# A change to a kernel

A Trainium2 kernel in Tile. Each change is traced through the code before it is run; then its result is given, and at the end why.

## The inputs

From the reference program:

~~~python
D_MODEL = 2048
BATCH = 1
SEQ = 256
DEPTH = 1
DEC_BATCH = 8
DEC_SEQ = 8
PAST_LEN = 2048
PAGE_SIZE = 128
MIX_WIDTH = D_MODEL
S5_WIDTH = MIX_WIDTH // 2
S5_GROUP = 16
S5_GROUPS = S5_WIDTH // S5_GROUP
S5_STATE = 64
HGRN_WIDTH = MIX_WIDTH - S5_WIDTH
HGRN_DK = 128
HGRN_DV = 128
HGRN_HEADS = HGRN_WIDTH // HGRN_DK
HGRN_CHUNK = 64
D_FF = 128 * ((8 * D_MODEL // 3 + 127) // 128)
IN_WIDTH = S5_WIDTH + 4 * HGRN_WIDTH
EPS = 1e-6
S5_DT_MIN = 1e-3
S5_DT_MAX = 1e-1
kernel_name = 'hymba_s5_hgrn2_macaron_decode_step'
_drawn_inputs = setup_inputs
def setup_inputs(seed: int = 0) -> dict:
    key = jax.random.key(seed)
    ks = jax.random.split(key, 32)
    f32 = jnp.float32
    nrm = lambda k, shape, s: jax.random.normal(k, shape, f32) * s
    G, N, Cg = S5_GROUPS, S5_STATE, S5_GROUP
    lam_im = (jnp.pi * jnp.arange(N, dtype=f32))[None, None, :] + nrm(ks[20], (DEPTH, G, N), 0.01)
    return {
        'x_prompt': nrm(ks[0], (BATCH, SEQ, D_MODEL), 1.0),
        'x_sample': nrm(ks[1], (DEC_BATCH, DEC_SEQ, D_MODEL), 1.0),
        'state_s5_re': nrm(ks[2], (DEPTH, DEC_BATCH, G, N), 0.3),
        'state_s5_im': nrm(ks[3], (DEPTH, DEC_BATCH, G, N), 0.3),
        'state_hgrn': nrm(ks[4], (DEPTH, DEC_BATCH, HGRN_HEADS, HGRN_DK, HGRN_DV), 0.5),
        'norm_pre': 1.0 + nrm(ks[5], (DEPTH, 3, D_MODEL), 0.02),
        'norm_post': 1.0 + nrm(ks[6], (DEPTH, 3, D_MODEL), 0.02),
        'ffn1_w_gate': nrm(ks[7], (DEPTH, D_MODEL, D_FF), D_MODEL ** -0.5),
        'ffn1_w_up': nrm(ks[8], (DEPTH, D_MODEL, D_FF), D_MODEL ** -0.5),
        'ffn1_w_down': nrm(ks[9], (DEPTH, D_FF, D_MODEL), D_FF ** -0.5),
        'ffn2_w_gate': nrm(ks[10], (DEPTH, D_MODEL, D_FF), D_MODEL ** -0.5),
        'ffn2_w_up': nrm(ks[11], (DEPTH, D_MODEL, D_FF), D_MODEL ** -0.5),
        'ffn2_w_down': nrm(ks[12], (DEPTH, D_FF, D_MODEL), D_FF ** -0.5),
        'w_in': nrm(ks[13], (DEPTH, D_MODEL, IN_WIDTH), D_MODEL ** -0.5),
        'w_out': nrm(ks[14], (DEPTH, MIX_WIDTH, D_MODEL), MIX_WIDTH ** -0.5),
        's5_lam_re': -0.5 + nrm(ks[15], (DEPTH, G, N), 0.01),
        's5_lam_im': lam_im,
        's5_log_dt': jax.random.uniform(ks[16], (DEPTH, G), f32,
                                        math.log(S5_DT_MIN), math.log(S5_DT_MAX)),
        's5_b_re': nrm(ks[17], (DEPTH, G, N, Cg), (2 * Cg) ** -0.5),
        's5_b_im': nrm(ks[18], (DEPTH, G, N, Cg), (2 * Cg) ** -0.5),
        's5_c_re': nrm(ks[19], (DEPTH, G, Cg, N), N ** -0.5),
        's5_c_im': nrm(ks[21], (DEPTH, G, Cg, N), N ** -0.5),
        's5_d': nrm(ks[22], (DEPTH, S5_WIDTH), 1.0),
        's5_w_glu': nrm(ks[23], (DEPTH, S5_WIDTH, S5_WIDTH), S5_WIDTH ** -0.5),
        's5_b_glu': nrm(ks[24], (DEPTH, S5_WIDTH), 0.01),
        'hgrn_lb': nrm(ks[25], (DEPTH, HGRN_WIDTH), 0.1),
        'hgrn_norm': 1.0 + nrm(ks[26], (DEPTH, HGRN_WIDTH), 0.02),
    }
def setup_inputs(seed=0):
    import zlib
    import numpy as np
    out = dict(_drawn_inputs(seed))
    spreads = {}
    factors = {'norm_post': 2.949, 's5_lam_re': 4.365, 's5_b_glu': 8.0, 'hgrn_norm': 4.708}
    for name, (base, spread) in spreads.items():
        noise = np.random.default_rng([zlib.crc32(name.encode()), seed]).standard_normal(out[name].shape)
        drawn = base * np.exp(spread * noise) if base else spread * noise
        out[name] = __import__('jax').numpy.asarray(drawn.astype(out[name].dtype))
    for name, factor in factors.items():
        out[name] = (out[name] * factor).astype(out[name].dtype)
    return out
~~~

## The kernel

This version passes the check below. Parts that the changes do not touch are left out, as marked.

~~~python
import numpy as np
import concourse.bass as bass
from concourse import mybir
F32 = mybir.dt.float32
F32R = mybir.dt.float32r
I32 = mybir.dt.int32
AF = mybir.ActivationFunctionType
OP = mybir.AluOpType
D = 2048
KC = D // 128
T = 320
TP = 256
TS = T - TP
DFF = 5504
FB = DFF // 128
GROUPS = [8, 8, 8, 8, 3, 8]
WIDE = 3
EPS = 1e-6
HALF = 1024
LEAD = 3
RAW = 2
PAIR = 2
HOLD = 8
FILL = 3
WARM_BETWEEN = 4
WARM = 7
BYPE = 9
BLK = 80
KEYS = 4
LAG = 2
WAIT = 5
TAKE = 2
NH = 8
G = 64
NJ = 40
LEVELS = (1, 2, 4, 8, 16, 32, 64)
MAGIC = 12582912.0
PI = 3.14159265358979323846
def plan():
    units = []
    def wide(blocks):
        tiles = [(w, k, c, key, k == 0, k == KC - 1, ("xg", k)) for k in range(KC) for (w, c, key) in blocks]
        for i in range(0, len(tiles), 16):
            units.append(tiles[i:i + 16])
    def full(w, c, key):
        units.append([(w, k, c, key, k == 0, k == KC - 1, ("xg", k)) for k in range(KC)])
# ... lines 47 to 49 left out
        def down(gi):
            f0, nf = starts[gi], GROUPS[gi]
            per = 2 if nf > 4 else 4
            for j in range(0, KC, per):
                units.append([(dn, f0 + f, j + b, ("d", n, gi, j + b), f == 0, f == nf - 1, ("hid", n, f0 + f))
                              for b in range(per) for f in range(nf)])
# ... lines 56 to 67 left out
        for hd in range(NH):
            for part in (2, 1, 3, 4):
                full(*z(8 * part + hd))
        def half(w, r0, n, key, rhs):
            for j in range(0, n, 2):
                order = [(b, k) for b in range(2) for k in range(8)]
                if j == 0:
                    order.sort(key=lambda p: p[1])
                units.append([(w, r0 + k, j + b, (key, j + b), k == 0, k == 7, (rhs, k)) for b, k in order])
# ... lines 77 to 83 left out
def pack_weights(units, weights):
    parts = []
    for tiles in units:
        a = np.empty((128, len(tiles), 128), np.float32)
        for i, (w, r, c, *_) in enumerate(tiles):
            a[:, i] = weights[w][128 * r:128 * r + 128, 128 * c:128 * c + 128]
        parts.append(a.reshape(-1))
    return np.concatenate(parts)
class Build:
# ... lines 93 to 105 left out
        self.after = []
        self.late = []
    def blk(self, dt=F32, name="b"):
        return self.pblk.tile([128, T], dt, tag="blk", name=name)
    def psum(self, name="ps"):
        return self.pps.tile([128, 512], F32, tag="ps", name=name)
    def run(self, ctx):
        tc = self.tc
        pool = lambda name, **k: ctx.enter_context(tc.tile_pool(name=name, **k))
# ... lines 115 to 119 left out
        self.pone = pool("one", bufs=1)
        self.ptwo = pool("two", bufs=2)
# ... lines 122 to 126 left out
    def setup(self):
        nc, a = self.nc, self.a
        c = self.pconst
        self.vecs = c.tile([128, 120], F32, name="vecs")
# ... lines 131 to 133 left out
        self.d_s5 = c.tile([16, G], F32, name="d_s5")
        self.b_glu = lambda k: self.vecs[:, 96 + k:97 + k]
        self.g_head = lambda k: self.vecs[:, 112 + k:113 + k]
        self.cst = c.tile([128, 400], F32, name="cst")
        self.ident = self.cst[:, 0:128]
# ... lines 139 to 143 left out
        self.eps = c.tile([128, 1], F32, name="eps")
        nc.vector.memset(self.eps, EPS)
        self.dummy = c.tile([128, 1], F32, name="dummy")
        self.one = c.tile([128, 1], F32, name="one")
# ... lines 148 to 152 left out
        self.masks = c.tile([128, 8 * 128 + 4], I32, name="masks")
        self.att = [c.tile([128, 448], F32, name=f"att{i}") for i in range(2)]
# ... lines 155 to 157 left out
        self.keys = [c.tile([128, T], F32, name=f"keys{i}") for i in range(KEYS)]
# ... lines 159 to 161 left out
        self.hsp = [a["x"], self.pdram.tile([128, KC, T], F32, name="hsp1"),
                    self.pdram.tile([128, KC, T], F32, name="hsp2")]
        self.side.append(self.mixer_consts())
        self.side.append(self.s5_build())
    def keep_warm(self, n, x):
        ps = self.psum()[:, :160]
        for _ in range(n):
            self.nc.tensor.matmul(ps, x[:, 0:128], x[:, 0:160], start=True, stop=True)
    def mixer_consts(self):
# ... lines 171 to 175 left out
        e = c.tile([128, 8], F32, name="lbe")
        p = c.tile([128, 8], F32, name="lbp")
        self.lb = c.tile([128, 8], F32, name="lb")
        self.oml = c.tile([128, 8], F32, name="oml")
# ... lines 180 to 189 left out
        for tiles in self.units:
# ... lines 191 to 232 left out
    def step(self):
        self.side = [g for g in self.side if next(g, "end") != "end"]
        self.behind = [g for g in self.behind if next(g, "end") != "end"]
    def load(self, u, pieces=1):
        u["raw"] = self.praw.tile([128, 2 * HALF], F32, tag="raw", name="raw")
        w = self.a["w"]
        n = u["n"]
        m = n // pieces
        for o in range(0, n, m):
            self.nc.sync.dma_start(u["raw"][:, o:o + m],
                                   bass.AP(tensor=w.tensor, offset=w.offset + u["off"] + o, ap=[[n, 128], [1, m]]))
    def cast_next(self, pieces=1):
        if self.split_at >= len(self.halves):
            return
        m = self.split_at
        u, o, tiles = self.halves[m]
        for j in range(m, min(m + 2 * RAW - 1, len(self.halves))):
            if self.halves[j][0]["raw"] is None:
                self.load(self.halves[j][0])
        n = len(tiles) * 128
        wh = self.pw.tile([128, HALF], F32R, tag="wh", name="wh")
        wl = self.pw.tile([128, HALF], F32R, tag="wl", name="wl")
        for p in range(0, n, n // pieces):
            q = slice(p, p + n // pieces)
            raw = u["raw"][:, o + q.start:o + q.stop]
            self.nc.scalar.activation(wh[:, q], raw, AF.Copy)
            self.todo.append((wl[:, q], raw, wh[:, q].bitcast(F32)))
        self.halves[m] = (u, o, tiles, wh, wl)
        self.split_at += 1
    def split_next(self):
        for wl, raw, wh in self.todo:
            self.nc.vector.tensor_tensor(wl, raw, wh, op=OP.subtract)
        self.todo = []
    def multiply(self, i):
        nc = self.nc
        u, o, tiles, wh, wl = self.halves[i]
        done = []
        for j, (w, r, c, key, first, last, rhs) in enumerate(tiles):
# ... lines 271 to 274 left out
            h, l = wh[:, 128 * j:128 * j + 128], wl[:, 128 * j:128 * j + 128]
            nc.tensor.matmul(ps, h, xh, start=first, stop=False)
            nc.tensor.matmul(ps, h, xl, start=False, stop=False)
            nc.tensor.matmul(ps, l, xh, start=False, stop=last)
            if last:
                done.append(key)
# ... lines 281 to 290 left out
        self.after = []
    def flush(self):
        for _, hl, x, hh in self.late:
            self.nc.vector.tensor_tensor(hl, x, hh.bitcast(F32), op=OP.subtract)
        self.late = []
    def get_rhs(self, key):
        if key[0] == "xg":
            self.more_xg(key[1] + 2)
            return self.xg[key[1]]
        while key not in self.rhs:
            assert self.side, key
            self.step()
        if any(key == late[0] for late in self.late):
            self.flush()
        return self.rhs[key]
    def split_act(self, key, x):
        nc = self.nc
        hh = self.blk(F32R, name="hh")
        hl = self.blk(F32R, name="hl")
        nc.scalar.activation(hh, x, AF.Copy)
        self.late.append((key, hl, x, hh))
        self.rhs[key] = (hh, hl)
    def rsqrt(self, ps, name):
        return self.rsqrt_end(ps, self.rsqrt_begin(ps), name)
    def rsqrt_begin(self, ps):
        y = self.blk(name="y")
        self.nc.scalar.activation(y, ps, AF.Abs_reciprocal_sqrt, bias=self.eps)
        return y
    def rsqrt_end(self, ps, y, name):
        nc = self.nc
        t = self.blk(name="t")
        r = self.blk(name=name)
        nc.vector.scalar_tensor_tensor(t, ps, EPS, y, op0=OP.add, op1=OP.mult)
        nc.vector.scalar_tensor_tensor(t, t, -0.5, y, op0=OP.mult, op1=OP.mult)
        nc.vector.scalar_tensor_tensor(r, t, 1.5, y, op0=OP.add, op1=OP.mult)
        return r
    def square_sum(self, st, src, k):
        nc = self.nc
        st["sq"] = self.blk(name="sq")
        nc.scalar.activation(st["sq"], src, AF.Square)
        if k == 0:
            st["ss"] = st["sq"]
        elif k < KC - 1:
            nc.vector.tensor_tensor(st["ss"], st["ss"], st["sq"], op=OP.add)
    def mean_square(self, st, between=lambda: None):
        ps = self.psum()[:, :T]
        self.nc.tensor.matmul(ps, self.mean_d, st["ss"], start=True, stop=False)
        between()
        self.nc.tensor.matmul(ps, self.mean_d, st["sq"], start=False, stop=True)
        return ps
    def load_h(self, n):
        self.h = [self.blk(name="h") for _ in range(KC)]
        for k in range(KC):
            self.nc.sync.dma_start(self.h[k], self.hsp[n][:, k])
    def prenorm_begin(self, n, r_post=None):
        self.xg = {}
        self.pre = dict(n=n, r_post=r_post)
        self.r = None
        self.xg_at = -1
        self.more_xg(2 if n > 0 else -1)
    def more_xg(self, k):
        while self.xg_at <= min(k, KC - 1):
            self.make_xg(self.xg_at)
            self.xg_at += 1
    def make_xg(self, k):
# ... lines 356 to 366 left out
        if k >= 0:
# ... lines 368 to 371 left out
            nc.vector.scalar_tensor_tensor(xl, self.h[k], self.gpre(n, k), xh.bitcast(F32), op0=OP.mult,
                                           op1=OP.subtract)
            self.xg[k] = (xh, xl)
        if new:
            if n > 0:
                nc.sync.dma_start(self.hsp[n][:, k + 1], h)
            self.xg[k + 1] = self.blk(F32R, name="xh")
            nc.scalar.activation(self.xg[k + 1], self.h[k + 1], AF.Identity, scale=self.gpre(n, k + 1))
    def prenorm_r(self):
        if self.r is None:
            self.r = self.rsqrt(self.mean_square(self.pre), "r")
        return self.r
    def fill_rest(self):
        while self.fill:
            self.fill.pop(0)()
            yield
    def accumulate(self, ps, j, first, last, n):
        nc = self.nc
        if first:
            if j == 0:
                self.acc = self.pbig.tile([128, KC, T], F32, tag="big", name="acc")
            nc.scalar.activation(self.acc[:, j], ps, AF.Copy)
            return
        nc.vector.tensor_tensor(self.acc[:, j], self.acc[:, j], ps, op=OP.add)
        if not last:
            return
        if j == 0:
            self.post = {}
# ... lines 400 to 402 left out
        if j < KC - 1:
            return
        self.rhs = {}
        assert len(self.fill) == (HOLD, 4, 0)[n]
        ms = self.mean_square(self.post, self.fill.pop(0) if self.fill else lambda: None)
        y = self.rsqrt_begin(ms)
        for f in self.fill[:FILL]:
# ... lines 410 to 415 left out
        if n < 2:
            self.prenorm_begin(n + 1, r_post=self.rsqrt_end(ms, y, "ra"))
            return
        sums = []
        def residual(k):
            if k < BYPE:
                sums.append(self.psum()[:, :T])
                nc.tensor.matmul(sums[k], self.ident, self.h[k], start=True, stop=False)
        for k in range(7):
            residual(k)
        r = self.rsqrt_end(ms, y, "ra")
        for k in range(KC):
            t, h = self.blk(name="t"), self.h[k]
            nc.vector.scalar_tensor_tensor(t, self.acc[:, k], self.gpost(n, k), r, op0=OP.mult, op1=OP.mult)
            if k < BYPE:
                nc.tensor.matmul(sums[k], self.ident, t, start=False, stop=True)
                nc.scalar.activation(h, sums[k], AF.Copy)
                if k == 6:
                    for j in range(7, BYPE):
                        residual(j)
            else:
                nc.vector.tensor_tensor(h, h, t, op=OP.add)
            nc.sync.dma_start(self.a["y"][:, k], h)
    def out_g(self, ps, n, f):
        nc = self.nc
        r = self.prenorm_r()
        t = self.blk(name="g")
        nc.vector.tensor_tensor(t, ps, r, op=OP.mult)
        nc.scalar.activation(t, t, AF.Silu)
        self.gate[f] = t
    def out_u(self, ps, n, f):
        nc = self.nc
        r = self.prenorm_r()
        u = self.blk(name="u")
        nc.vector.tensor_tensor(u, ps, r, op=OP.mult)
        def gated():
            nc.vector.tensor_tensor(u, u, self.gate.pop(f), op=OP.mult)
            self.split_act(("hid", n, f), u)
        self.after.append(gated)
    def out_d(self, ps, n, gi, j):
        self.accumulate(ps, j, gi == 0, gi == len(GROUPS) - 1, 0 if n == 1 else 2)
    def exp(self, y, x, n):
        nc = self.nc
# ... lines 459 to 461 left out
        nc.vector.tensor_scalar(t, r, 1.4426950408889634, MAGIC, op0=OP.mult, op1=OP.add)
        nc.vector.tensor_scalar(q, t, MAGIC, None, op0=OP.subtract)
        nc.vector.tensor_scalar(t.bitcast(I32), q, 127.0, 8388608.0, op0=OP.add, op1=OP.mult)
        yield
# ... lines 466 to 475 left out
    def sine(self, y, full, fine, rough, ph, n, mag):
# ... lines 477 to 479 left out
        nc.vector.tensor_scalar(k, t, MAGIC, None, op0=OP.add)
        nc.vector.tensor_scalar(k, k, MAGIC, None, op0=OP.subtract)
        yield
        nc.vector.scalar_tensor_tensor(t, k, -6.28125, fine, op0=OP.mult, op1=OP.add)
# ... lines 484 to 492 left out
    def s5_build(self):
        nc, a = self.nc, self.a
        self.md_in = self.pdram.tile([128, G // 2, 128], F32, name="md_in")
        self.md_c = self.pdram.tile([128, G, 64], F32, name="md_c")
        self.md_t = self.pdram.tile([128, G // 2, 64], F32, name="md_t")
        self.kd = self.pdram.tile([16, G, 64], F32, name="kd")
        tt, ts, stt = nc.vector.tensor_tensor, nc.vector.tensor_scalar, nc.vector.scalar_tensor_tensor
# ... lines 500 to 504 left out
        yield
        nc.sync.dma_start(self.md_t, zero[:, None, :64].to_broadcast([128, G // 2, 64]))
        lr, li, dt = par[:, 0:64], par[:, 64:128], par[:, 128:192]
        yield from pause(3)
# ... lines 509 to 511 left out
        tt(x1, lr, dt, op=OP.mult)
        tt(ang, li, dt, op=OP.mult)
        ahr = self.blk(F32R, name="ahr")
        nc.scalar.activation(ahr[:, :64], ang, AF.Copy)
        ah = ahr[:, :64].bitcast(F32)
        yield
        tt(al, ang, ah, op=OP.subtract)
        yield
        n = 5 * G
        v = lambda t: t[:, :n].rearrange("p (g m) -> p g m", m=5)
        by = lambda t: t[:, :, None].to_broadcast([128, G, 5])
        mt = self.mtab[:, None, :].to_broadcast([128, G, 5])
        e, full, fine, rough, p1, p2 = (self.blk(name="pt") for _ in range(6))
        tt(v(e), by(x1), mt, op=OP.mult)
        tt(v(full), by(ang), mt, op=OP.mult)
        yield
        tt(v(fine), by(ah), mt, op=OP.mult)
        tt(v(rough), by(al), mt, op=OP.mult)
# ... lines 530 to 535 left out
        at = self.blk(name="at")
        ar, ai = at[:, 0:64], at[:, 64:128]
        self.power = {}
        for m in (1, 4, 8, 16, 32):
# ... lines 540 to 545 left out
            if m > 1:
                pt = self.pconst.tile([128, 128], F32, name=f"a{m}")
                out = self.power[m] = (pt[:, 0:64], pt[:, 64:128])
            else:
                out = (ar, ai)
            for y, ph in zip(out, (2, 3)):
# ... lines 552 to 557 left out
        t1 = zu[:, 0:64]
        ts(ar, ar, 1.0, None, op0=OP.subtract)
        tt(den, lr, lr, op=OP.mult)
        tt(t0, li, li, op=OP.mult)
        tt(den, den, t0, op=OP.add)
        nc.vector.reciprocal(den, den)
        yield
        tt(zr, ar, lr, op=OP.mult)
        tt(t0, ai, li, op=OP.mult)
        tt(zr, zr, t0, op=OP.add)
        tt(zr, zr, den, op=OP.mult)
        yield
        tt(zi, ai, lr, op=OP.mult)
        tt(t1, ar, li, op=OP.mult)
        tt(zi, zi, t1, op=OP.subtract)
        tt(zi, zi, den, op=OP.mult)
        yield
        def make(quad, gl, b1, b2, bs, cr, ci):
# ... lines 576 to 578 left out
            for out, n, x1_, x2_ in ((pb, 4, b1, b2), (ca, 5, cr, ci)):
                o, tmp = four(out, n), four(self.blk(name="tmp"), n)
                x = lambda t: v(t)[:, gl:gl + 4, None, :].to_broadcast([128, 4, n, 16])
                p = lambda t: t[:, 4 * quad:4 * quad + 4, 0:n, None].to_broadcast([128, 4, n, 16])
                tt(tmp, x(x1_), p(p1), op=OP.mult)
                tt(o, x(x2_), p(p2), op=OP.mult)
# ... lines 585 to 591 left out
            def products():
                t.append(self.psum())
                for g in range(2):
                    nc.tensor.transpose(t[0][:, 128 * g:128 * g + 128], pb[:, 128 * g:128 * g + 128], self.ident)
                for g in range(4):
                    nc.tensor.matmul(t[0][0:16, 256 + 64 * g:320 + 64 * g], bs[:, 16 * (gl + g):16 * (gl + g) + 16],
                                     ca4[:, g, 0:4, :].rearrange("p m c -> p (m c)"), start=True, stop=True)
            def take():
                t.extend([self.blk(name="bc"), self.blk(name="kt")])
                nc.scalar.activation(t[1][:, :256], t[0][:, :256], AF.Copy)
                nc.scalar.activation(t[2][0:16, :256], t[0][0:16, 256:512], AF.Copy)
            if quad < G // 4 - HOLD:
                products()
                yield from pause(2)
                take()
            else:
                self.fill.append(lambda: (products(), take()))
                while not t:
                    yield
            bc, kt = t[1:]
            yield
            for g in range(4):
                d = kt[0:16, 64 * g:64 * g + 16]
                stt(d, self.ident[0:16, 0:16], self.d_s5[:, 4 * quad + g:4 * quad + g + 1], d, op0=OP.mult, op1=OP.add)
            yield from pause(2)
            nc.sync.dma_start(self.md_in[:, 2 * quad:2 * quad + 2, :].rearrange("p g n -> p (g n)"), bc[:, :256])
            nc.sync.dma_start(self.kd[:, 4 * quad:4 * quad + 4, :].rearrange("c g n -> c (g n)"), kt[0:16, :256])
            self.quads += 1
        self.quads = 0
        for q in range(4):
# ... lines 622 to 626 left out
            yield from pause(4)
            z = lambda t: t[:, g0:g0 + 16, None].to_broadcast([128, 16, 16])
            tt(v(b1), v(br), z(zr), op=OP.mult)
            tt(v(tm), v(bi), z(zi), op=OP.mult)
            tt(v(b1), v(b1), v(tm), op=OP.subtract)
            yield
            tt(v(b2), v(bi), z(zr), op=OP.mult)
            tt(v(tm), v(br), z(zi), op=OP.mult)
            tt(v(b2), v(b2), v(tm), op=OP.add)
            yield
            nc.scalar.activation(bs[0:64, :256], b1[0:64, :256], AF.Copy)
            nc.scalar.activation(bs[64:128, :256], b2[64:128, :256], AF.Copy)
            for t in (cr, ci):
                ts(t[:, :256], t[:, :256], self.sign, None, op0=OP.mult)
            yield
            for j in range(4):
                self.side.append(make(4 * q + j, 4 * j, b1, b2, bs, cr, ci))
                yield from pause(PAIR)
        while not self.scanning:
            yield
        kd = self.kd.rearrange("c (pair par) n -> c par pair n", par=2)
# ... lines 648 to 652 left out
    def out_z(self, ps, c):
# ... lines 654 to 657 left out
        if part == 0:
# ... lines 659 to 663 left out
            self.u[i] = t
            return
        if part == 2:
            self.heads[i] = {}
            self.side.append(self.head(i))
        nc.vector.tensor_tensor(t, ps, r, op=OP.mult)
# ... lines 670 to 674 left out
    def s5(self):
        nc, a = self.nc, self.a
        tt = nc.vector.tensor_tensor
        du = self.pdram.tile([8, 128, T], F32, name="du")
        big = self.pbig.tile([128, 2, NJ, G], F32, tag="big", name="vs")
        S, V = big[:, 0], big[:, 1]
        U = self.pone.tile([128, G // 2, 2 * NJ], F32, name="U")
        first, mout = {}, {}
        m_in = lambda b: S.rearrange("p j g -> p (j g)")[:, 512 * (b % 4):512 * (b % 4) + 512]
        def load_in(b):
            nc.sync.dma_start(m_in(b), self.md_in[:, 4 * b:4 * b + 4, :].rearrange("p g n -> p (g n)"))
        def load_out(b):
            m = mout[b] = [self.blk(name="mo")[:, :256] for _ in range(3)]
            for i in range(2):
                nc.sync.dma_start(m[i], self.md_c[:, 8 * b + 4 * i:8 * b + 4 * i + 4, :].rearrange("p g n -> p (g n)"))
            nc.sync.dma_start(m[2], self.md_t[:, 4 * b:4 * b + 4, :].rearrange("p g n -> p (g n)"))
        def gather(b0):
            for b in range(b0, b0 + 4):
                nc.sync.dma_start(du[b], self.u.pop(b))
            yield
            src = du[b0:b0 + 4].rearrange("b (g par c) t -> c par (b g) t", par=2, c=16)
            for k in range(4):
                for par in range(2):
                    r = 64 * par + 16 * (3 - k)
                    nc.sync.dma_start(U[r:r + 16, 4 * b0:4 * b0 + 16, :], src[:, par, :, 80 * k:80 * k + 80])
        def take_in(b, ps):
            x = first[b] = self.blk(name="vf")
            for par in range(2):
                src = ps[par][:, :T].rearrange("p (g e i) -> p g e i", e=2, i=NJ)
                nc.scalar.activation(x.rearrange("p (g par i) -> p g par i", par=2, i=NJ)[:, :, par], src[:, :, 0], AF.Copy)
                nc.scalar.activation(V[:, :, 8 * b + par:8 * b + 8:2].rearrange("p i g -> p g i"), src[:, :, 1], AF.Copy)
        def block(t, b):
            return t[:, :, 8 * b:8 * b + 8].rearrange("p i g -> p g i")
        def inputs(b0):
            for b in range(b0, b0 + 4):
                ps = [self.psum() for _ in range(2)]
                for g in range(4):
                    for par in range(2):
                        h = slice(64 * par, 64 * par + 64)
                        nc.tensor.matmul(ps[par][:, 80 * g:80 * g + 80], m_in(b)[h, 128 * g:128 * g + 128],
                                         U[h, 4 * b + g, :], start=True, stop=True)
                if b + 4 < 8:
                    load_in(b + 4)
# ... lines 718 to 723 left out
        def blockwise(b, out, state):
            x = first[b].rearrange("p (g i) -> p g i", i=NJ)
            x, v = (x, out) if state is None else (state, x)
            w = self.blk(name="w5").rearrange("p (g i) -> p g i", i=NJ)
            ar, ai = (t[:, 8 * b:8 * b + 8, None].to_broadcast([128, 8, NJ]) for t in self.power[4])
            recur(out, x, v, w, ar, ai)
        def recur(out, x, v, w, ar, ai):
            lo, hi = slice(0, 64), slice(64, 128)
            tt(w[lo], x[hi], ai[hi], op=OP.mult)
            tt(w[hi], x[lo], ai[lo], op=OP.mult)
            tt(w, w, v, op=OP.add)
            tt(out, x, ar, op=OP.mult)
            tt(out, out, w, op=OP.add)
        def advance(m, out, x, v, w, n):
            recur(out, x, v, w, *(t[:, None, :].to_broadcast([128, n, G]) for t in self.power[m]))
        def tmp(n):
            return self.blk(name="w5")[:, :n * G].rearrange("p (j g) -> p j g", g=G)
        while len(self.u) < 4:
            yield
# ... lines 743 to 746 left out
        yield from inputs(0)
        while 7 not in self.u:
            yield
        yield
# ... lines 751 to 754 left out
        assert self.quads == G // 4
        self.scanning = True
        nc.gpsimd.memset(S[:, 0, :], 0.0)
        nc.sync.dma_start(S[:, 32:40, :], a["s5_0"])
# ... lines 759 to 764 left out
        fin = self.pone.tile([128, 1, G], F32, name="fin")
        for j in range(8):
            advance(32, S[:, 4 * j + 4:4 * j + 5] if j < 7 else fin, S[:, 4 * j:4 * j + 1], V[:, 4 * j + 3:4 * j + 4],
                    tmp(1), 1)
            yield
# ... lines 770 to 781 left out
        dy = self.pdram.tile([4, G, 16, 2 * NJ], F32, name="dy")
# ... lines 783 to 788 left out
        for b in range(8):
# ... lines 790 to 795 left out
            for g in range(4):
                for par in range(2):
                    h = slice(64 * par, 64 * par + 64)
                    nc.tensor.matmul(o(g, par), mt[h, 64 * g:64 * g + 64], U[h, 4 * b + g, :], start=True, stop=False)
                for par in range(2):
                    i = 2 * g + par
                    nc.tensor.matmul(o(g, par), (c0, c1)[i // 4][:, 64 * (i % 4):64 * (i % 4) + 64],
                                     big[:, :, :, 8 * b + i], start=False, stop=True)
            if b + 2 < 8:
                load_out(b + 2)
            self.side.append(self.s5_take(b, ps, U, dy))
            del first[b]
    def s5_take(self, b, ps, U, dy):
        yield
        self.nc.scalar.activation(U[:, 4 * b:4 * b + 4, :].rearrange("p g j -> p (g j)"), ps[:, :T], AF.Copy)
        if b % 4 == 3:
            self.side.append(self.s5_scatter(b - 3, U, dy))
# ... lines 813 to 823 left out
            y[b] = self.blk(name="ys")
            nc.sync.dma_start(y[b].rearrange("p (k j) -> p k j", j=2 * NJ),
                              dy[:, 8 * b:8 * b + 8].rearrange("k g c j -> (g c) k j"))
        yield from pause(2)
        for b in range(b0, b0 + 4):
            nc.scalar.activation(y[b], y[b], AF.Gelu_apprx_tanh)
        for b in range(b0, b0 + 4):
            if b % 2 == 0:
                yield
            self.ys[b] = y[b]
            self.split_act(("ys", b), y[b])
    def out_glu(self, ps, j):
        nc = self.nc
        sg, y = self.blk(name="sg"), self.blk(name="yg")
        nc.scalar.activation(sg, ps, AF.Sigmoid, bias=self.b_glu(j))
        step = lambda x: x.rearrange("p (k e i) -> p k e i", k=4, e=2)
        nc.vector.tensor_tensor(y.rearrange("p (i e k) -> p k e i", k=4, e=2), step(self.ys[j]), step(sg), op=OP.mult)
        self.split_act(("yg", j), y)
    def split_heads(self):
        for hd in range(NH):
            while hd >= len(self.yo):
                yield
            self.split_act(("yh", hd), self.yo[hd])
            yield
    def out_wa(self, ps, j):
        if j == 0:
            self.side.append(self.split_heads())
        self.accumulate(ps, j, True, False, 1)
    def out_wb(self, ps, j):
        self.accumulate(ps, j, False, True, 1)
    def head(self, hd):
        nc, a, z = self.nc, self.a, self.heads[hd]
        tt, ts, stt = nc.vector.tensor_tensor, nc.vector.tensor_scalar, nc.vector.scalar_tensor_tensor
        act, mm, cp = nc.scalar.activation, nc.tensor.matmul, nc.vector.copy_predicated
        P, k, Sf = z["f"], self.blk(name="k"), self.blk(name="Sf")
        nc.gpsimd.memset(Sf, 1.0)
        act(P, P, AF.Identity, scale=self.oml[:, hd:hd + 1], bias=self.lb[:, hd:hd + 1])
        act(k, P, AF.Identity, scale=-1.0, bias=self.one)
        while "q" not in z:
            yield
        q = z["q"]
        A = self.att[hd % 2]
        qp, ks, qt, pa, x = {}, {1: k}, {}, {}, {}
        right = lambda t, h: t.rearrange("p (b two h) -> p b two h", two=2, h=h)[:, :, 1, :]
        flat = lambda t, h: t.rearrange("p (b h) -> p b h", h=h)
        diag = self.masks[:, 896:1024]
        def level(i):
            h = 1 << i
            n = T if h <= 4 else TP
            sides = lambda t: t[:, :n].rearrange("p (b two h) -> p b two h", two=2, h=h)
            if i % 2 == 0:
                qt[i // 2] = self.blk(name="qp")
            qp[h] = qt[i // 2][:, 160 * (i % 2):160 * (i % 2) + n // 2]
            tt(flat(qp[h], h), sides(q)[:, :, 1, :], sides(P)[:, :, 1, :], op=OP.mult)
            if 1 < h <= 16:
                ks[h] = self.keys[self.key_at % len(self.keys)]
                self.key_at += 1
                tt(sides(ks[h])[:, :, 0, :], sides(k)[:, :, 0, :], sides(Sf)[:, :, 0, :], op=OP.mult)
            elif h > 16:
                if h != 64:
                    x["kc"] = self.blk(name="kc")
                ks[h] = x["kc"][:, 128 * (h == 64):128 * (h == 64) + 128]
                tt(flat(ks[h], h), sides(k)[:, :, 0, :], sides(Sf)[:, :, 0, :], op=OP.mult)
            last = lambda t, s: sides(t)[:, :, s, h - 1:h].to_broadcast([128, n // (2 * h), h])
            tt(sides(Sf)[:, :, 0, :], sides(Sf)[:, :, 0, :], last(P, 1), op=OP.mult)
            if h < 128:
                tt(sides(P)[:, :, 1, :], sides(P)[:, :, 1, :], last(P, 0), op=OP.mult)
        def pairs(i):
            ps = pa[i] = self.psum()
            for j in (0, 1):
                h = 4 ** i << j
                if h == 128:
                    mm(ps[:, 128:256], ks[h], qp[h], start=True, stop=True)
                    continue
                if h >= 32:
                    for b in range(TP // (2 * h)):
                        p, c = (2 * h * b) % 128, 128 * j + h * b
                        if h == 32:
                            c = 128 * j + 32 * (b // 2)
                        mm(ps[p:p + h, c:c + h], ks[h][:, h * b:h * b + h], qp[h][:, h * b:h * b + h],
                           start=True, stop=True)
                    continue
                for t in range(2):
                    mm(ps[:, 128 * j + 64 * t:128 * j + 64 * t + 64], ks[h][:, 128 * t:128 * t + 128],
                       qp[h][:, 64 * t:64 * t + 64], start=True, stop=True)
                if h <= 4:
                    mm(ps[0:64, 256 + 32 * j:288 + 32 * j], ks[h][:, TP:], qp[h][:, 128:160], start=True, stop=True)
            if i == 3:
                for t in range(2):
                    mm(ps[:, 256 + 128 * t:384 + 128 * t], k[:, 128 * t:128 * t + 128], q[:, 128 * t:128 * t + 128],
                       start=True, stop=True)
            if i == 2:
                mm(ps[0:64, 256:320], k[:, TP:], q[:, TP:], start=True, stop=True)
        def take(i):
            ps = pa.pop(i)
            for j in (0, 1):
                h = 4 ** i << j
                if h == 128:
                    act(A[:, 256:384], ps[:, 128:256], AF.Copy)
                    continue
                if h >= 32:
                    for p in range(0, 128, 2 * h):
                        act(A[p:p + h, 0:256].rearrange("p (t c) -> p t c", t=2)[:, :, p + h:p + 2 * h],
                            flat(ps[p:p + h, 128 * j:128 * j + 2 * h], h), AF.Copy)
                    continue
                m = self.masks[:, 128 * (2 * i + j):128 * (2 * i + j) + 128]
                cp(right(A[:, 0:256], h), flat(m, h), flat(ps[:, 128 * j:128 * j + 128], h))
                if h <= 4:
                    cp(right(A[0:64, 384:448], h), flat(m[0:64, 0:32], h), flat(ps[0:64, 256 + 32 * j:288 + 32 * j], h))
            if i == 3:
                for t in range(2):
                    cp(A[:, 128 * t:128 * t + 128], diag, ps[:, 256 + 128 * t:384 + 128 * t])
            if i == 2:
                cp(A[0:64, 384:448], diag[0:64, 0:64], ps[0:64, 256:320])
        def turn(name, src):
            ps = x[name] = self.psum()
            for t in range(2):
                nc.tensor.transpose(ps[:, 128 * t:128 * t + 128], src[:, 128 * t:128 * t + 128], self.ident)
            nc.tensor.transpose(ps[0:64, 256:384], src[:, TP:], self.ident)
        def turned(name):
            ps, t, s = x[name], self.blk(name="tok"), self.blk(name="toks")
            act(t[:, :256], ps[:, :256], AF.Copy)
            act(s[0:64, :128], ps[0:64, 256:384], AF.Copy)
            x[name] = (t[:, 0:128], t[:, 128:256], s[0:64, :128])
        def load():
            x["s0"] = self.ptwo.tile([128, 8, 128], F32, tag="s0", name="s0")
            nc.sync.dma_start(x["s0"], a["hgrn_0"][:, hd])
        def ends():
            x["qs"] = x["kc"][:, 256:320]
            tt(x["qs"], q[:, TP:], P[:, TP:], op=OP.mult)
            x["kt"] = self.blk(name="kt")
            tt(x["kt"], k, Sf, op=OP.mult)
            x["tot"] = self.ptwo.tile([128, 8], F32, tag="tot", name="tot")
            act(x["tot"], P[:, TP:].rearrange("p (b t) -> p b t", t=8)[:, :, 7], AF.Copy)
        def batches():
            x["vb"] = self.ptwo.tile([64, 4, 128], F32, tag="vb", name="vb")
            for b in range(4):
                act(x["vb"][:, b], x["v"][2], AF.Identity,
                    scale=self.masks[0:64, 1024 + b:1025 + b].bitcast(F32))
        def outputs():
            po, s0, v = self.psum()[:, :T], x["s0"], x["v"]
            x["o"] = po
            mm(po[:, 0:128], v[0], A[:, 0:128], start=True, stop=True)
            mm(po[:, 128:256], v[0], A[:, 256:384], start=True, stop=False)
            mm(po[:, 128:256], v[1], A[:, 128:256], start=False, stop=True)
            mm(po[:, 256:320], v[2], A[0:64, 384:448], start=True, stop=False)
        def from_states():
            po, s0 = x["o"], x["s0"]
            for b in range(8):
                mm(po[:, 256 + 8 * b:264 + 8 * b], s0[:, b], x["qs"][:, 8 * b:8 * b + 8], start=False, stop=b == 7)
        def states():
            x["st"] = st = [None, None, self.psum()]
            kt, v = x["kt"], x["v"]
            for t in range(2):
                mm(st[2][:, 0:128], kt[t], v[t], start=t == 0, stop=t == 1)
        def prompt_states():
            x["sp"] = self.blk(name="sp")
            act(x["sp"][:, 0:128], x["st"][2][:, 0:128], AF.Copy)
            x["st"][2] = None
            nc.sync.dma_start(a["hgrn_p"][:, hd], x["sp"][:, 0:128])
        def sample_states(t):
            ps = x["st"][t] = self.psum()
            mm(ps, x["kt"][2][32 * t:32 * t + 32], x["vb"][32 * t:32 * t + 32].rearrange("p b v -> p (b v)"),
               start=True, stop=True)
        def held_states(t):
            sample_states(t)
            e = [self.blk(name="st")[:, :256] for _ in range(2)]
            for i in range(2):
                act(e[i], x["st"][t][:, 256 * i:256 * i + 256], AF.Copy)
            x["held", t] = e
        def decay():
            for b in range(8):
                act(x["s0"][:, b], x["s0"][:, b], AF.Identity, scale=x["tot"][:, b:b + 1])
        def square():
            x["sq"] = self.blk(name="sq")
            act(x["sq"], x["o"], AF.Square)
        def new_states(t):
            s4 = x["s0"][:, 4 * t:4 * t + 4].rearrange("p b v -> p (b v)")
            tt(s4, s4, x["st"][t], op=OP.add)
            x["st"][t] = None
        def held_new_states(t):
            for i in range(2):
                s2 = x["s0"][:, 4 * t + 2 * i:4 * t + 2 * i + 2].rearrange("p b v -> p (b v)")
                tt(s2, s2, x["held", t][i], op=OP.add)
        def mean():
            x["ms"] = self.psum()[:, :T]
            mm(x["ms"], self.mean_h, x["sq"], start=True, stop=True)
        def store():
            nc.sync.dma_start(a["hgrn_s"][:, hd], x["s0"])
        def finish():
            r = self.rsqrt_end(x["ms"], x["y"], "rh")
            o = x["y"] = self.blk(name="o")
            tt(o, x["o"], r, op=OP.mult)
            stt(o, o, self.g_head(hd), z["g"], op0=OP.mult, op1=OP.mult)
        end = 9 + LAG + WAIT
        steps = [(i, lambda i=i: level(i)) for i in range(8)]
        steps += [(2 * i + 1 + LAG, lambda i=i: pairs(i)) for i in range(4)]
        steps += [(4, lambda: turn("v", z["v"])), (6, batches), (6 + LAG, load), (8, ends),
                  (8 + LAG, lambda: turn("kt", x["kt"])), (10 + LAG, states), (end, outputs), (end + 1, from_states),
                  (end + 2, decay), (end + 2, mean)]
        early = [(2 * i + TAKE + LAG, lambda i=i: take(i)) for i in range(4)]
        early += [(5, lambda: turned("v")), (9 + LAG, lambda: turned("kt")), (11 + LAG, prompt_states),
                  (end + 2, square), (end + 3, lambda: x.update(y=self.rsqrt_begin(x["ms"]))), (end + 4, finish),
                  (end + 5, lambda: self.yo.append(x["y"]))]
        for t in range(2):
            if hd < NH - 2:
                steps.append((end + 2 + t, lambda t=t: sample_states(t)))
                early.append((end + 4 + t, lambda t=t: new_states(t)))
            else:
                steps.append((10 + LAG, lambda t=t: self.fill.append(lambda: held_states(t))))
        x["t"] = 0
        def first():
            for at, f in sorted(early, key=lambda p: p[0]):
                while x["t"] + 1 < at or at >= end + 4 and "g" not in z:
                    yield
                f()
            x["done"] = True
        self.first.append(first())
        for at, f in sorted(steps, key=lambda p: p[0]):
            while x["t"] < at:
                yield
                x["t"] += 1
            while at == 4 and "v" not in z:
                yield
            f()
        while "done" not in x:
            yield
            x["t"] += 1
        if hd >= NH - 2:
            for t in range(2):
                while ("held", t) not in x:
                    yield
                held_new_states(t)
                yield
        store()
def pause(n):
    for _ in range(n):
        yield
def constants():
    cst = np.zeros((128, 400), np.float32)
    cst[:, 0:128] = np.eye(128)
    cst[:, 128:256] = 1.0 / D
    cst[:, 256:384] = 1.0 / 128
    cst[:, 384:389] = np.arange(5)
    low, high = slice(0, 64), slice(64, 128)
    cst[low, 393], cst[high, 393] = np.pi / 2, 0
    cst[low, 394], cst[high, 394] = np.pi, np.pi / 2
    cst[:, 395] = np.pi / 2
    cst[low, 397], cst[high, 397] = 1, -1
    s = np.arange(128)[:, None]
    masks = np.zeros((128, 1028), np.int32)
    for i, h in enumerate(LEVELS):
        t = np.arange(128).reshape(-1, 2, h)[:, 1].reshape(-1)
        m = (s // h) % 2 == 0
        m = m & (s // (2 * h) == t // (2 * h))
        masks[:, 128 * i:128 * i + 128] = np.concatenate([m, m], 1)
    masks[:, 896:1024] = np.eye(128)
    masks[:, 1024:1028] = (s % 32 // 8 == np.arange(4)).astype(np.float32).view(np.int32)
    return {"cst": cst, "masks": masks}
def arrays(inp, units):
    inp = {n: np.asarray(v) for n, v in inp.items()}
    f = np.ascontiguousarray
    cols = lambda v: v.reshape(-1, 128).T
    x = np.concatenate([inp["x_prompt"].reshape(TP, D), inp["x_sample"].reshape(TS, D)], 0)
    A = {"x": f(x.T.reshape(KC, 128, T).transpose(1, 0, 2))}
    names = ["ffn1_w_gate", "ffn1_w_up", "ffn1_w_down", "ffn2_w_gate", "ffn2_w_up", "ffn2_w_down",
             "w_in", "w_out", "s5_w_glu"]
    A["w"] = pack_weights(units, {n: inp[n][0] for n in names})
    A["vecs"] = f(np.concatenate([cols(inp[n]) for n in ("norm_pre", "norm_post", "s5_b_glu", "hgrn_lb",
                                                        "hgrn_norm")], 1))
    A["d_s5"] = f(inp["s5_d"].reshape(G, 16).T)
# ... lines 1095 to 1102 left out
    A.update(constants())
    return A
OUT = {"y": (128, KC, T), "s5p": (128, G), "s5s": (128, 8, G), "hgrn_p": (128, NH, 128), "hgrn_s": (128, NH, 8, 128)}
def results(r):
    f = np.ascontiguousarray
    y = r["y"].transpose(2, 1, 0).reshape(T, D)
    p, s = r["s5p"], r["s5s"]
    return (f(y[:TP]).reshape(1, TP, D), f(y[TP:]).reshape(8, 8, D),
            f(p[:64].T)[None, None], f(p[64:].T)[None, None],
            f(r["hgrn_p"].transpose(1, 0, 2))[None, None],
            f(s[:64].transpose(1, 2, 0))[None], f(s[64:].transpose(1, 2, 0))[None],
            f(r["hgrn_s"].transpose(2, 1, 0, 3))[None])
def build(nc, tc, A, O):
    from contextlib import ExitStack
    with ExitStack() as ctx:
        Build(tc, {**A, **O}, plan()).run(ctx)
def kernel(**inputs):
    import concourse.bacc as bacc
    import concourse.tile as tile
    from concourse.bass_utils import run_bass_kernel_spmd
    A = arrays(inputs, plan())
    nc = bacc.Bacc("TRN2", target_bir_lowering=False, num_devices=1)
    ins = {n: nc.dram_tensor(n, v.shape, mybir.dt.from_np(v.dtype), kind="ExternalInput").ap() for n, v in A.items()}
    outs = {n: nc.dram_tensor(n, s, F32, kind="ExternalOutput").ap() for n, s in OUT.items()}
    with tile.TileContext(nc) as tc:
        build(nc, tc, ins, outs)
    r = run_bass_kernel_spmd(nc, [A], core_ids=[0])
    return results(r.results[0])
~~~

## The check

Each version is built for the chip and then run in the instruction-level simulator with its race detector on. The run must end, and the outputs must be finite and agree with the reference within bounds. A version can fail by a data race, a semaphore race, a deadlock, NaN or inf, wrong values, a read of memory that it has not written, or a refusal by the build. The simulator fills memory that was never written with NaN and refuses most reads of bytes that still belong to an earlier tile. Tile gives a tile its slot at its first write; tiles of one tag take their slots in the order in which the code first writes them, while other ready work may be reordered; a deadlock over slots is found when the kernel is built.

## Change 1, to the kernel above

~~~diff
--- before.py
+++ after.py
@@ -863,6 +863,7 @@
             yield
         q = z["q"]
         A = self.att[hd % 2]
+        held = hd >= NH - 2
         qp, ks, qt, pa, x = {}, {1: k}, {}, {}, {}
         right = lambda t, h: t.rearrange("p (b two h) -> p b two h", two=2, h=h)[:, :, 1, :]
         flat = lambda t, h: t.rearrange("p (b h) -> p b h", h=h)
@@ -935,16 +936,35 @@
                     cp(A[:, 128 * t:128 * t + 128], diag, ps[:, 256 + 128 * t:384 + 128 * t])
             if i == 2:
                 cp(A[0:64, 384:448], diag[0:64, 0:64], ps[0:64, 256:320])
+        def thrice(name, src):
+            if not held:
+                x[name, 0] = self.blk(name="rep")[:, :192]
+                act(x[name, 0].rearrange("p (t c j) -> p t c j", t=2, c=3),
+                    src[:, TP:].rearrange("p (t j) -> p t j", t=2)[:, :, None, :].to_broadcast([128, 2, 3, 32]), AF.Copy)
         def turn(name, src):
             ps = x[name] = self.psum()
             for t in range(2):
                 nc.tensor.transpose(ps[:, 128 * t:128 * t + 128], src[:, 128 * t:128 * t + 128], self.ident)
-            nc.tensor.transpose(ps[0:64, 256:384], src[:, TP:], self.ident)
+            if held:
+                nc.tensor.transpose(ps[0:64, 256:384], src[:, TP:], self.ident)
+                return
+            for t in range(2):
+                nc.tensor.transpose(ps[0:96, 256 + 128 * t:384 + 128 * t], x[name, 0][:, 96 * t:96 * t + 96], self.ident)
         def turned(name):
-            ps, t, s = x[name], self.blk(name="tok"), self.blk(name="toks")
+            ps, t = x[name], self.blk(name="tok")
             act(t[:, :256], ps[:, :256], AF.Copy)
-            act(s[0:64, :128], ps[0:64, 256:384], AF.Copy)
-            x[name] = (t[:, 0:128], t[:, 128:256], s[0:64, :128])
+            x[name] = [t[:, 0:128], t[:, 128:256], None]
+            if held or name == "v":
+                s = self.blk(name="toks")
+                x[name][2] = s[0:64, :128]
+                for p in ((0, 64),) if held else ((0, 32), (32, 64)):
+                    o = 256 + (128 if p[0] else 0)
+                    act(s[p[0]:p[1], :128], ps[p[0]:p[1], o:o + 128], AF.Copy)
+            if not held:
+                e = x[name, 3] = self.blk(F32R, name="three")[0:96, :256]
+                act(e, ps[0:96, 256:512], AF.Copy)
+                r = slice(32, 64) if name == "v" else slice(64, 96)
+                tt(e[r], ps[r, 256:512], e[r].bitcast(F32), op=OP.subtract)
         def load():
             x["s0"] = self.ptwo.tile([128, 8, 128], F32, tag="s0", name="s0")
             nc.sync.dma_start(x["s0"], a["hgrn_0"][:, hd])
@@ -956,7 +976,15 @@
             x["tot"] = self.ptwo.tile([128, 8], F32, tag="tot", name="tot")
             act(x["tot"], P[:, TP:].rearrange("p (b t) -> p b t", t=8)[:, :, 7], AF.Copy)
         def batches():
-            x["vb"] = self.ptwo.tile([64, 4, 128], F32, tag="vb", name="vb")
+            if not held:
+                x["vb"] = self.pone.tile([96, 2, 4, 128], F32R, tag="vb", name="vb")
+                for b in range(4):
+                    act(x["vb"][:, :, b], x["v", 3].bitcast(F32).rearrange("p (t v) -> p t v", t=2), AF.Identity,
+                        scale=self.masks[0:96, 1024 + b:1025 + b].bitcast(F32))
+                return
+            if hd == NH - 2:
+                self.vb_held = self.pone.tile([96, 2, 4, 128], F32, tag="vb", name="vb")
+            x["vb"] = self.vb_held[0:64, NH - 1 - hd]
             for b in range(4):
                 act(x["vb"][:, b], x["v"][2], AF.Identity,
                     scale=self.masks[0:64, 1024 + b:1025 + b].bitcast(F32))
@@ -983,6 +1011,9 @@
             nc.sync.dma_start(a["hgrn_p"][:, hd], x["sp"][:, 0:128])
         def sample_states(t):
             ps = x["st"][t] = self.psum()
+            if not held:
+                mm(ps, x["kt", 3][:, 128 * t:128 * t + 128], x["vb"][:, t].rearrange("p b v -> p (b v)"), start=True, stop=True)
+                return
             mm(ps, x["kt"][2][32 * t:32 * t + 32], x["vb"][32 * t:32 * t + 32].rearrange("p b v -> p (b v)"),
                start=True, stop=True)
         def held_states(t):
@@ -1018,15 +1049,15 @@
         end = 9 + LAG + WAIT
         steps = [(i, lambda i=i: level(i)) for i in range(8)]
         steps += [(2 * i + 1 + LAG, lambda i=i: pairs(i)) for i in range(4)]
-        steps += [(4, lambda: turn("v", z["v"])), (6, batches), (6 + LAG, load), (8, ends),
-                  (8 + LAG, lambda: turn("kt", x["kt"])), (10 + LAG, states), (end, outputs), (end + 1, from_states),
+        steps += [(4, lambda: thrice("v", z["v"])), (5, lambda: turn("v", z["v"])), (end - 2, batches), (6 + LAG, load), (8, ends),
+                  (8, lambda: thrice("kt", x["kt"])), (8 + LAG, lambda: turn("kt", x["kt"])), (10 + LAG, states), (end, outputs), (end + 1, from_states),
                   (end + 2, decay), (end + 2, mean)]
         early = [(2 * i + TAKE + LAG, lambda i=i: take(i)) for i in range(4)]
-        early += [(5, lambda: turned("v")), (9 + LAG, lambda: turned("kt")), (11 + LAG, prompt_states),
+        early += [(6, lambda: turned("v")), (9 + LAG, lambda: turned("kt")), (11 + LAG, prompt_states),
                   (end + 2, square), (end + 3, lambda: x.update(y=self.rsqrt_begin(x["ms"]))), (end + 4, finish),
                   (end + 5, lambda: self.yo.append(x["y"]))]
         for t in range(2):
-            if hd < NH - 2:
+            if not held:
                 steps.append((end + 2 + t, lambda t=t: sample_states(t)))
                 early.append((end + 4 + t, lambda t=t: new_states(t)))
             else:
@@ -1049,7 +1080,7 @@
         while "done" not in x:
             yield
             x["t"] += 1
-        if hd >= NH - 2:
+        if held:
             for t in range(2):
                 while ("held", t) not in x:
                     yield
~~~

### Trace

1. The diff, hunk by hunk.
   - `held = hd >= NH - 2`: true for heads 6 and 7.
   - `thrice`: a new "blk" tile `rep`, 192 columns, written by ScalarE from the last 64 columns of `src`.
   - `turn`: unheld heads write `ps[0:96, 256:512]` in two transposes instead of `ps[0:64, 256:384]`.
   - `turned`: a list instead of a tuple, `toks` only in some cases, and a new F32R "blk" tile `three` with a VectorE subtract over part of it.
   - `batches`: `vb` moves from `ptwo` [64,4,128] to `pone` [96,2,4,128]; heads 6 and 7 share `self.vb_held`.
   - `sample_states`: one F32R matmul over 96 rows for unheld heads.
   - Schedule: `turn("v")` 4 to 5, `turned("v")` 5 to 6, `batches` 6 to `end - 2`, and `thrice` at 4 and 8.
   - Two conditions are renamed to `held`.

2. `thrice`: the source is `src[:, TP:]` as [128,2,64/2], broadcast to [128,2,3,32]. The output is 2·3·32 = 192 columns, all written. Column 96t+32c+j holds token 32t+j. For a partition and three free dimensions the shapes match. A zero step is only in the input. The destination names every element once.

3. `turn`: the inputs are `x[name, 0][:, 0:96]` and `[:, 96:192]`, each 128 partitions by 96. The outputs are [96,128] at columns 256 and 384 of one 2 KiB bank, ending at 512. Row 32c+j of half t is token 32t+j. Does a later transpose spoil the earlier ones by clearing bits? The Trainium skill's PSUM page says a first matmul clears bits over the bank, not data, and nothing accumulates here. The data of the earlier ones stays.

4. `turned` for "v" in an unheld head. `toks` rows 0:32 come from `ps[0:32, 256:384]`, that is c=0, t=0, tokens 0..31. Rows 32:64 come from `ps[32:64, 384:512]`, that is c=1, t=1, tokens 32..63. So `v[2]` still holds the 64 tokens in order at full F32, as `outputs` expects. For "kt" the third entry is None. Its readers: `states` uses `kt[0]` and `kt[1]`; the unheld `sample_states` reads `x["kt", 3]`; only the held path reads `x["kt"][2]`, and there `held` makes it. No None is reached.

5. `three`: ScalarE writes all 96 rows, 256 columns, as F32R. VectorE then overwrites rows 32:64 (v) or 64:96 (kt) with `ps[r] - e[r]`. In0 is PSUM and in1 is SBUF, so one tensor input from PSUM only; both and the output start in the same quadrant. Output and in1 are the identical range, so each element is read before it is replaced in the stream. Every write to the tile has dtype F32R, like `hl` in `flush`.

6. Values. Rows of v: (vh, vl, vh). Rows of kt: (kh, kh, kl). The sum over 96 rows is kh·vh + kh·vl + kl·vh, the same three-product split that `multiply` uses for weights. Only kl·vl is dropped. The precision matches the rest of the kernel.

7. `batches`, unheld: the output `x["vb"][:, :, b]` is [96,2,128], the input `three` viewed as [96,2,128]. The scale is `masks[0:96, 1024+b]`, defined by `s % 32 // 8 == b`, so it repeats in each group of 32 rows. Row 32c+j of half t belongs to batch 4t + j//8. `x["vb"][:, t]` flattened is [96,512]; the product is [128,512], one bank, columns 128b for state 4t+b. `new_states(t)` adds it to `s0[:, 4t:4t+4]`. The indices agree. The scale is 0 or 1, so the rounded values pass unchanged, and b = 0..3 covers the whole tile.

8. Held heads. Head 6 writes `vb_held[0:64, 1]`, head 7 `[0:64, 0]`; the slices are disjoint. The fill is appended at 10+LAG = 12 but `batches` now runs at 16−2 = 14. Could a fill run before `x["vb"]` exists? The four fills are run from `accumulate` after the last block with `len(self.fill)` 4, on the last `out_wb`. `split_heads` waits for `self.yo` of all eight heads, which is appended at end+5 = 21 in head time. Since `wa` starts that generator and `wb` is the accumulation with `last`, the heads' outputs are in by then, if `wb` takes the "yh" keys as the names suggest (the lines in `plan` are left out). Step 14 precedes 21 in each head.

9. `vb` has one slot now. Is head h+1's `batches` (14) emitted before head h's second `sample_states` (end+3 = 19)? That would need heads spaced under 5 steps. Steps per unit are in `stream`, left out. But `att` has two plain tiles: head h+2 begins `take` into `att` at t=3 while head h's `outputs` reads it at 16. Since the earlier version is right, 2·spacing + 3 exceeds 16, so spacing is about 7 or more. Then `batches` of the next head falls at 21 or later. Stalls occur only at "q" and at 4, before all these steps, in every head alike. Head 6's `vb_held` waits for head 5 by the same margin, and head 7 allocates nothing.

10. Schedule. At 4, `level(4)` comes first in the sorted list and the `while at == 4` wait for "v" precedes it, so `thrice("v")` has `z["v"]`. `turn` at 5 follows; `turned` in `first()` runs when t+1 ≥ 6, one step after. At 8, `ends` stands before `thrice("kt")` in the list and the sort is stable, so `x["kt"]` exists. `turn("kt")` at 10 evaluates `x["kt"]` before replacing it. `batches` at 14 is after both `turned` calls.

11. PSUM slots: `turn("v")` shares step 5 with `pairs(1)`, then both are released by `take(1)` and `turned`. At spacing 8 the other heads are at 13 and 21; the state bank made at 12 is released by `prompt_states` before 13, so the pressure does not meet the busy point at 18–19.

12. Space. `vb` was 2 slots of 4·128·4 = 2048 B; it is 1 of 4096 B, so no growth. The "blk" tag is unchanged in size (if `BLK` is its count), but live tiles rise: `three` for v from 6 to 14, `rep` at 4–5 and 8–10, the v tile one step longer. `toks` for kt is replaced by `three`. That is about two or three more live among overlapping heads. Against 80 slots: xg takes 32, `vf` 8, `mo` about 6, heads about 20, temporaries a few, near 72 before. The sum cannot be closed exactly because lines of `s5` and `inputs` are left out; it appears to fit, though narrowly.

13. The 96-row matmul has both operands F32R, starting at partition 0, output on 128 partitions. No rule of operands is met against it. `x["vb"]` and `three` are fully written before it.

14. No certain fault was found. The riskiest new access is the single `vb` slot rewritten by the next head; it is closed by the `att` reuse through `self.att[hd % 2]`, which bounds the head spacing above the five steps needed. The remaining risk is a slot deadlock on "blk". The forecast is a pass.

Verdict before the run: it passes the check (chance of passing: 77 in 100).

### Result

The version passed the check. It also gave the right result on a Trainium2 chip.

## Why change 1 passed

A near version deadlocked:

~~~text
DeadlockException: Deadlock detected!
Tile vb_14471 (needed by I-14472, InstActivation from kernel.py::987) is waiting for a slot of tag 'vb' (without tag= or offset=, a tile's tag is its name) of pool 'one' (bufs=1); all of that tag's slots are held by vb_14088.
Tile raw_14513 (needed by I-14514, InstDMACopy from kernel.py::242) is waiting for a slot of tag 'raw' (without tag= or offset=, a tile's tag is its name) of pool 'raw' (bufs=2); all of that tag's slots are held by raw_14363, raw_14438.
If the tiles on a line above must be live at the same time, raise bufs= for their tag or give some of them another tag.
  line 1156, in kernel: with tile.TileContext(nc) as tc:
~~~

From that version to this one:

~~~diff
--- before.py
+++ after.py
@@ -983,5 +983,7 @@
                         scale=self.masks[0:96, 1024 + b:1025 + b].bitcast(F32))
                 return
-            x["vb"] = self.pone.tile([96, 2, 4, 128], F32, tag="vb", name="vb")[0:64, NH - 1 - hd]
+            if hd == NH - 2:
+                self.vb_held = self.pone.tile([96, 2, 4, 128], F32, tag="vb", name="vb")
+            x["vb"] = self.vb_held[0:64, NH - 1 - hd]
             for b in range(4):
                 act(x["vb"][:, b], x["v"][2], AF.Identity,
~~~

The fragile place is the one slot of `vb` in `pone` (`bufs=1`) at heads 6 and 7. Their sample products do not run when the head runs: `held_states` is put on `self.fill`, and `accumulate` pops it after the mixer's last block. So `x["vb"]` of both heads must live at once.

`if hd == NH - 2:` allocates a single [96,2,4,128] tile, and `self.vb_held[0:64, NH - 1 - hd]` gives head 6 index 1 and head 7 index 0. Head 7 asks for no slot, so nothing has to be released in between.

The near version called `self.pone.tile(...)` in each held head. Its message shows `vb_14471`, needed by an activation, waiting while `vb_14088` holds the only slot. Line 987 is the `act` of the held branch, and the repair takes away only head 7's allocation, so these are heads 7 and 6: head 6's reads sit in fills, which `accumulate` runs only once both heads have listed theirs, after head 7's `batches`. The second line, `raw` full, is likely the same stop: the casts, which must run before `raw` can be freed, are also ScalarE activations.

For heads 0 to 5 the slot is freed by `sample_states` at 18 and 19, and the passing build shows that this suffices. The rule, that a slot frees only after the last access of its tile, fits the message and the repair.

The trace in hindsight. Steps 8 and 9 decided it: "the slices are disjoint" and "head 7 allocates nothing". The closing step named the reuse between successive heads as riskiest, while the run shows the sharing by heads 6 and 7 was the delicate point.

Step 9 is false in "Stalls occur only at "q" and at 4": `at >= end + 4 and "g" not in z` stalls the early list from 20, and `while "done" not in x` stalls after the steps. Neither delays `sample_states` at 18 and 19.

Step 9's spacing bounds only the sum of two gaps, and rests on even spacing from left-out `stream`. Step 8's order of `wb` and step 12's "near 72 before" also rest on left-out lines. The pass shows that the order holds and that the "blk" tiles fit; it does not show that the count was 72.

To carry over. When a tile moves to a tag with `bufs=1`, list every user whose last access is deferred, here by `self.fill`, and check that no second allocation of that tag is first written before that access is emitted, unless Tile may reorder the two.
